# A change to a kernel

A Trainium2 kernel in raw Bass. Each change is traced through the code before it is run; then its result is given, and at the end why.

## The inputs

From the reference program:

~~~python
D_MODEL = 1024
BATCH = 1
SEQ = 256
DEPTH = 2
GRID_W = 64
CTX_LEN = 256
HEAD_DIM = 64
A_HEADS = 8
A_KV_HEADS = 2
B_HEADS = 8
NB_KH_MAX = 8
NB_KW = 16
C_HEADS = 16
C_KV_HEADS = 2
C_WINDOW = 128
Q_BLOCK = 128
D_FF = 2816
CONV_W = 3
ROPE_THETA = 10000.0
LN_EPS = 1e-5
RMS_EPS = 1e-6
NEG = -1e30
DN_ALPHA = (2 * DEPTH) ** 0.25
DN_BETA = (8 * DEPTH) ** -0.25
N_EVEN = (DEPTH + 1) // 2
N_ODD = DEPTH // 2
A_Q = A_HEADS * HEAD_DIM
A_KV = A_KV_HEADS * HEAD_DIM
B_W = B_HEADS * HEAD_DIM
EVEN_IN = A_Q + 2 * A_KV + 3 * B_W
EVEN_MIX = A_Q + B_W
C_Q = C_HEADS * HEAD_DIM
C_KV = C_KV_HEADS * HEAD_DIM
ODD_IN = C_Q + 2 * C_KV
ODD_MIX = C_Q
EPS = 1e-6
CONV_CH = 512
CONV_WIDTH = 31
N_HEADS = 8
V_DIM = 2 * HEAD_DIM
QK_W = N_HEADS * 2 * HEAD_DIM
ATTN_W = N_HEADS * V_DIM
ROPE_BASE = 10000.0
POOL_CH = 512
POOL_WINDOWS = (2, 4, 8, 16)
POOL_GROUP = POOL_CH // len(POOL_WINDOWS)
N_BRANCH = 3
D_FF_2 = -(-(8 * D_MODEL) // (3 * 256)) * 256
N_MOD = 6
COL_A = 0
def setup_inputs(seed=0):
    out = dict(first_inputs(seed))
    for name, value in second_inputs(seed + 1).items():
        if name != "x":
            out[name + "_2"] = value
    return out
def setup_inputs(seed=0):
    import zlib
    import numpy as np
    out = dict(_drawn_inputs(seed))
    spreads = {}
    factors = {'ctx': 4.601,
     'ada_b': 5.574,
     'ev_q_gain': 8.0,
     'ev_k_gain': 8.0,
     'ev_rpb': 8.0,
     'od_sink': 8.0,
     'ffn_conv_b': 8.0,
     'g_pre_mix_2': 6.291,
     'g_post_mix_2': 6.661,
     'b_gate_2': 8.0,
     'conv_b_2': 8.0,
     'conv_ln_g_2': 8.0,
     'conv_ln_b_2': 8.0,
     'lam_q1_2': 8.0,
     'lam_k1_2': 8.0,
     'lam_q2_2': 3.695,
     'lam_k2_2': 4.314,
     'subln_g_2': 8.0,
     'g_pre_ffn_2': 5.025,
     'g_post_ffn_2': 7.005}
    for name, (base, spread) in spreads.items():
        noise = np.random.default_rng([zlib.crc32(name.encode()), seed]).standard_normal(out[name].shape)
        drawn = base * np.exp(spread * noise) if base else spread * noise
        out[name] = __import__('jax').numpy.asarray(drawn.astype(out[name].dtype))
    for name, factor in factors.items():
        out[name] = (out[name] * factor).astype(out[name].dtype)
    return out
~~~

## The kernel

This version passes the check below. Parts that the changes do not touch are left out, as marked.

~~~python
from contextlib import ExitStack
import math
import numpy as np
import concourse.bass as bass
from concourse import mybir
F32 = mybir.dt.float32
F32R = mybir.dt.float32r
ALU = mybir.AluOpType
ACT = mybir.ActivationFunctionType
AX_X = mybir.AxisListType.X
P = 128
D = 1024
KC = D // P
S = 256
TOK = 2 * S
TT = TOK // P
HD = 64
# ... lines 18 to 36 left out
    at, out = 0, {}
# ... lines 38 to 54 left out
    def __init__(self, name, groups, tiles, n, emptied, kind="features", halved=True, source=None, first=0, skip=0):
        self.name, self.groups, self.tiles, self.n, self.kind, self.halved = name, groups, tiles, n, kind, halved
        self.emptied = emptied if isinstance(emptied, tuple) else (emptied, emptied)
        self.per = len(tiles)
        self.source, self.first, self.skip = source or name, first, skip
# ... lines 60 to 66 left out
def plan_linears():
# ... lines 68 to 116 left out
    slab, emptied, last, half = 0, {"scalar": 0, "vector": 0}, {i: None for i in (0, 1, 4, 5)}, 0
# ... lines 118 to 120 left out
        L.empty0 = dict(emptied)
        L.before = [last[i] for i in ((0, 1, 4, 5) if L.kind == "values" else (L.bank, L.bank + 1))]
# ... lines 123 to 135 left out
SPARE, WIDE = 11, 14
def plan_spare():
    order, loads = {}, {}
    uses, last = [0] * (SPARE + WIDE), [0] * (SPARE + WIDE)
    for first, slots, start, parts, places in ((0, SPARE, 8, ("1_1_0",), [("mix1_0", g, 3) for g in (4, 5, 6)] + [("mix1_0", 7, 2), ("up1_0", 3, 5)]),
                          (0, SPARE, 8, ("2_1_0", "2_1_1"), [("merge_0", g, 1) for g in (5, 6, 7)] +
                           [("out_0", g, 2) for g in (4, 5, 6, 7)] + [("up2_0", 3, 21)]),
                          (SPARE, WIDE, 0, ("2_1_2",), [("branch_1", 3, WIDE), ("up2_1", 3, 2)])):
# ... lines 144 to 154 left out
def build(nc, T):
    LIN, ORDER = plan_linears()
    SPARE_ORDER, SPARE_LOADS = plan_spare()
    ctx = ExitStack()
    with ctx:
        def sem(name):
            return ctx.enter_context(nc.semaphore(name))
        bank = [ctx.enter_context(nc.psum_tensor(f"bank{i}", [P, 512], F32)) for i in range(8)]
        where = [-(-nc.sbuf_base // 32) * 32]
        def region(words):
            at = where[0]
            where[0] += -(-4 * words // 32) * 32
            return at
        def view(name, at, words, dt=F32):
            return nc.alloc_sbuf_tensor_at(name, [P, words], dt, offset=at)
        def sb(name, words):
            return view(name, region(words), words)
        R_H, R_L = region(KC * TOK), region(KC * TOK)
        R_1, R_2, R_C = region(24 * TOK), region(24 * TOK), region(8 * TOK)
        R_W, R_WH = region(RING * SLAB * P), region(RING * SLAB * P)
        X_ = sb("x", KC * TOK)
        BIG = view("big", R_1, 24 * TOK)
        QK_ = view("qk", R_2, 16 * TOK)
        VT_ = view("v_tokens", R_2 + 4 * 16 * TOK, TT * D)
        HF = view("h_space", R_H, KC * TOK)
# ... lines 180 to 186 stand in the diff
        mod = sb("mod", 4 * 96)
        mods = sb("mod_derived", 2 * 4 * 16)
        cvec = sb("cvec", 32)
        padded = sb("cvec_padded", NPADDED)
        pick = sb("pick", 16)
        small = sb("small", 16)
        nsink = sb("minus_sink", 16)
        NS = 32
        smax = sb("smax", NS)
        ssum = sb("ssum", NS)
        srec = sb("srec", NS)
        ssink = sb("ssink", NS)
        assert where[0] <= nc.sbuf_usable_end
        HH_, HL_ = view("h_high", R_H, KC * TOK, F32R), view("h_low", R_L, KC * TOK, F32R)
# ... lines 201 to 212 stand in the diff
        spare = view("spare_slabs", R_1, SPARE * SLAB * P)
        SPARES = [spare[:, i * SLAB * P:(i + 1) * SLAB * P].rearrange("p (q n) -> p q n", q=4) for i in range(SPARE)]
        SPARES += [t[:, 4 * i:4 * i + 4, S:TOK] for t, count in ((G, 6), (QK, 2), (X, 2), (O, 2), (SC, 2)) for i in range(count)]
        VALUES1 = [SC[:, i, :] for i in range(2)]
        ROOT = [RS_[:, :], TMP_[:, 0:TOK]]
# ... lines 218 to 223 left out
        PW = S + 2 * POOL_PAD
        PADS = BIG[:, 0:12 * PW]
        PP = PADS[:, 0:8 * PW].rearrange("p (c s n) -> p c s n", c=4, s=2)
# ... lines 227 to 246 left out
        def vcol(layer, at, n=1):
# ... lines 248 to 257 left out
        emptied = {"scalar": sem("banks_emptied_by_scalar"), "vector": sem("banks_emptied_by_vector")}
# ... lines 259 to 277 left out
        rope_mm = sem("rope_product_done")
        rope_done = sem("rope_chunk_done")
        hsq_ready, hsum_done, hroot_ready, hnorm_done = sem("head_square"), sem("head_sum"), sem("head_root"), sem("head_norm")
        sc_done, nm_ready, ex_ready, pr_ready = sem("scores_done"), sem("max_ready"), sem("exp_ready"), sem("probs_ready")
# ... lines 282 to 287 stand in the diff
        lam_ready, lam_exp = sem("lam_ready"), sem("lam_exp")
        sub_sq, sub_root, sub_inverse = sem("subln_square"), sem("subln_root"), sem("subln_inverse")
        diagonal_ready, head_turned = sem("head_diagonal_ready"), sem("head_turned_and_scaled")
        out_sem = sem("out_stored")
# ... lines 292 to 367 left out
                    group(At(L, g, g % L.step, None))
        def begin(L, ahead, slabs=range(AHEAD_SLABS)):
            for k in slabs:
# ... lines 371 to 376 stand in the diff
                for qt in tiles:
                    keys = slice(0, TOK) if qt < 2 else slice(S, TOK)
                    k0 = keys.start // P
                    v0 = vcols + (0 if shared else c * P)
                    halves = [slice(HD * i, HD * i + HD) for i in range(2)]
                    out.append(dict(
                        subs=[(G[rows, qchunk + c, qt * P:(qt + 1) * P], G[rows, kchunk + (0 if shared else c), keys])
                              for rows in halves],
                        T=keys.stop - keys.start, diff=False, sink=c if sink else None,
                        masks=None if qt >= 2 or mask is None else [mask(2 * c + i, qt) for i in range(2)],
                        v=[[VT[:, k0 + t, v0 + HD * i:v0 + HD * i + HD] for t in range((keys.stop - keys.start) // P)]
                           for i in range(2)],
                        rows=halves, out=O[:, chunk0 + c, qt * P:(qt + 1) * P]))
            return out
        def units_diff(tiles):
            out = []
            for h in range(8):
                for qt in tiles:
                    keys = slice(0, TOK) if qt < 2 else slice(S, TOK)
                    k0 = keys.start // P
                    subs = [(QK[HD * i:HD * i + HD, h, qt * P:(qt + 1) * P], QK[HD * i:HD * i + HD, 8 + h, keys])
                            for i in range(2)]
                    out.append(dict(subs=subs, T=keys.stop - keys.start, masks=None, diff=True, sink=None,
                                    v=[[VT[:, k0 + t, h * P:(h + 1) * P] for t in range((keys.stop - keys.start) // P)]],
                                    rows=[slice(0, P)], out=O[:, h, qt * P:(qt + 1) * P]))
            return out
        def pairs_of_heads(qchunk, kchunk, chunk0, vcols, tiles, mask, sink, shared):
            out = []
            for c in range(8 if sink else 4):
                for qt in tiles:
# ... lines 407 to 416 stand in the diff
                        rows=halves, out=O[:, chunk0 + c, qt * P:(qt + 2) * P]))
            return out
        def pairs_of_maps(tiles):
            out = []
            for h in range(8):
                for qt in tiles:
# ... lines 423 to 430 stand in the diff
        class Steps:
            def __init__(self, pairs, diff, beside, shares):
                self.pairs, self.diff, self.beside = pairs, diff, beside
                self.sets = 1 if diff else 2
                self.scores = DIFF_SCORES if diff else PAIR_SCORES
                self.probt = STEP_DIFF_PROBT if diff else STEP_PROBT
                self.tiles, self.first, self.owner = [], [], []
                for j, pair in enumerate(pairs):
                    uses = [(0,), (1,)] if pair["T"] == TOK else [(0, 1)]
# ... lines 440 to 457 left out
        BESIDE = {"block1": ("1_0_1", "1_0_2", "1_1_1"), "window": ("2_0_0", "1_1_2"),
                  "diff_0": ("2_0_1", "2_0_2"), "diff_1": ()}
        STEPS = {
            "block1": Steps(pairs_of_heads(0, 4, 0, 0, (0, 2), None, False, True) +
                            pairs_of_heads(5, 9, 4, P, (0, 2), lambda h, qt: BIAS[:, h, qt, :], False, False),
                            False, BESIDE["block1"], [3] + [3, 3, 3, 4] + [3, 3, 3, 3, 4] * 2),
            "diff_0": Steps(pairs_of_maps((0, 2)), True, BESIDE["diff_0"], [0] + [2, 2, 2, 2, 2, 3, 3] * 2),
        }
        ATT = {
# ... lines 467 to 494 left out
        for share, last in zip(TAP_SHARE, CONV_DONE):
# ... lines 496 to 541 left out
        def _(pe):
            n = Tally()
            def linear(name, rhs, waits=(), extra=None, arriving=None, between=None):
# ... lines 545 to 559 left out
                def tile(at, j, i, kc):
# ... lines 561 to 563 left out
                    first, last = kc == 0, j == L.per - 1 and i == tiles - 1
# ... lines 565 to 584 left out
                def group(at):
                    opening = arriving is not None and isinstance(at.g, int) and at.g < 2
                    if opening and name not in ("merge_1", "up1_1", "glu_1") and L.per == 1 and L.groups > 1:
                        if at.g == 1:
                            return
                        pair = [At(L, g, g, None) for g in range(2)]
# ... lines 591 to 633 left out
            def mod_turn(name):
                space = MODS[name][1]
                n["rows"] += 1
                pe.wait_ge(rows_copied, n["rows"])
# ... lines 638 to 672 left out
            def row_stat(first, w, rows, b):
# ... lines 674 to 677 left out
                pe.wait_ge(row_ready, rows)
                pe.matmul(bank[b][:, 0:w], ONES, X[:, KC - 1, cols], start=False, stop=True).then_inc(stat_done, 1)
            def square_stat(name, sq, b):
# ... lines 681 to 684 left out
                pe.wait_ge(emptied["scalar"], L.empty0["scalar"] + KC)
                quarter_sum(b, L.n, sq[:, KC - 1, 0:L.n], False, True).then_inc(stat_done, 1)
            def rope(chunk, after):
                n["rope"] += 1
                pe.wait_ge(*after)
                if n["rope"] > 2:
                    pe.wait_ge(rope_done, n["rope"] - 2)
                pe.matmul(bank[2 + n["rope"] % 2][:, 0:S], ROT, chunk, start=True, stop=True).then_inc(rope_mm, 1)
            def value_turn(src, last, tiles):
                n["value"] += 1
                j = n["value"]
                pe.wait_ge(emptied["scalar"], last)
# ... lines 697 to 701 left out
            def values_by_token(name, spaces, beside=None):
                L = LIN[name]
                at, tiles = L.empty0["scalar"], L.n // P
                def extra(g):
                    if g:
                        value_turn(spaces[(g - 1) % 2], at + g, tiles)
                    if beside is not None:
                        beside(g)
                linear(name, of_h(L.n, L.first), extra=extra)
                value_turn(spaces[(L.groups - 1) % 2], at + L.groups, tiles)
            def values_beside(name, between):
                L = LIN[name]
                for f in range(L.groups):
# ... lines 715 to 718 left out
                    for j in range(L.per):
# ... lines 720 to 722 left out
                        for k in range(2):
                            kc, cols = 2 * j + k, slice(k * P, k * P + P)
                            first, last = kc == 0, kc == KC - 1
# ... lines 726 to 732 left out
            def modulation_beside(A, first, last):
                for k in range(first, last):
                    if k and k % 16 == 0:
                        pe.wait_ge(rows_copied, n["rows"] + k // 16)
                    mod_slab(A.beside[k // 16], k % 16)
            def attend_steps(name):
                A = STEPS[name]
                e0, t0, u0 = n["sub"], n["turned"], n["unit"]
# ... lines 741 to 755 stand in the diff
                            k = A.sets * s + i - (2 - A.sets)
                            pe.wait_ge(pr_ready, t0 + k + 1)
                            if k >= 2:
# ... lines 759 to 763 left out
                def values(j):
                    pair, uses = A.pairs[j], A.of(j)
# ... lines 766 to 768 left out
                    last = pair["T"] // P - 1
# ... lines 770 to 797 left out
            def attend(name):
                units, beside = ATT[name], BESIDE[name]
# ... lines 800 to 804 left out
                def scores(u):
                    if u >= 2:
                        pe.wait_ge(ex_ready, j0 + 2 * u - 2)
                    for i, (q, k) in enumerate(units[u]["subs"]):
                        pe.matmul(banks[(2 * u + i) % 4][:, 0:units[u]["T"]], q, k, start=True, stop=True).then_inc(sc_done, 1)
# ... lines 810 to 819 left out
                def values(u):
# ... lines 821 to 824 left out
                    last = unit["T"] // P - 1
# ... lines 826 to 835 left out
                for u in range(len(units)):
                    if u + AHEAD < len(units):
                        scores(u + AHEAD)
                    for k in range(mods_until(units, slabs, u), mods_until(units, slabs, u + 1)):
                        if k and k % 16 == 0:
                            pe.wait_ge(rows_copied, n["rows"] + k // 16)
# ... lines 842 to 891 left out
            for l in range(2):
                w = TOK if l == 0 else S
                if l == 0:
                    def head_norm(g):
                        j = g - 2
                        if 0 <= j < 5:
# ... lines 898 to 900 left out
                            pe.matmul(bank[6 + j % 2][:, :], HEADS, QK[:, 8 + j, :], start=True, stop=True).then_inc(hsum_done, 1)
# ... lines 902 to 909 left out
                    pe.wait_ge(rope_done, n["rope"])
                    attend_steps("block1")
                else:
# ... lines 913 to 920 left out
                    pe.wait_ge(rope_done, n["rope"])
# ... lines 922 to 925 left out
                pe.wait_ge(rows_copied, n["rows"] + len(parts))
# ... lines 927 to 977 left out
            for l in range(2):
# ... lines 979 to 991 left out
                pe.wait_ge(emptied["scalar"], g4.empty0["scalar"] + 4)
                (attend, attend_steps)[l == 0](f"diff_{l}")
                pe.wait_ge(o_ready, n["unit"])
                beside = BESIDE[f"diff_{l}"]
                halves = chunk_ready()[0][1]
                def head(g):
                    if g == 0:
                        pe.wait_ge(h_ready, halves)
                        pe.wait_ge(rows_copied, n["rows"] + len(beside))
# ... lines 1001 to 1029 left out
                part = ("2_1_0", "2_1_2")[l]
# ... lines 1031 to 1062 left out
        def _(act):
            n = Tally()
            def ahead(what):
# ... lines 1066 to 1070 left out
                nc.scalar.copy(wh[:, cols], raw[:, cols]).then_inc(high_ready, 1)
# ... lines 1072 to 1088 left out
            def values_by_token(name, spaces, beside=None, between=None):
                L = LIN[name]
                tiles, first = L.n // P, L.first // P
                def turned(c):
                    n["value"] += 1
                    act.wait_ge(value_turned, n["value"])
                    src = bank[4 + n["value"] % 2][:, 0:L.n].rearrange("p (t d) -> p t d", t=tiles)
                    nc.scalar.copy(VT[:, first:first + tiles, c * P:(c + 1) * P], src).then_inc(value_copied, 1)
                def one(at):
                    act.wait_ge(slab_done, at.full())
                    nc.scalar.copy(spaces[at.g % 2][:, 0:L.n], bank[at.u % 2][:, 0:L.n]).then_inc(emptied["scalar"], 1)
                    if beside is not None:
                        beside(at.g)
                    if at.g:
                        turned(at.g - 1)
                products(name, one, between)
                turned(L.groups - 1)
# ... lines 1106 to 1113 left out
            def full(at, summed_too=True):
                act.wait_ge(slab_done, at.full())
                if side_by_side(at):
                    nc.scalar.copy(TMP[:, at.u % 2, S:TOK], bank[at.u % 2][:, S:TOK]).then_inc(moved, 1)
                    if summed_too:
                        act.wait_ge(summed, at.g + (SUMS[at.L.name] - 1))
            def mod_copy(name):
# ... lines 1121 to 1127 left out
                nc.scalar.copy(space[:, 0:256], bank[b][:, 0:256]).then_inc(rows_copied, 1)
# ... lines 1129 to 1159 left out
            def high(dst, src, count, w, ready=None):
                for c in range(count):
# ... lines 1162 to 1164 left out
                    nc.scalar.copy(dst(c)[:, 0:w], src(c)[:, 0:w]).then_inc(hh_ready, 1)
            def high_out(c):
                w = TOK if n["layer"] == 0 else S
                nc.scalar.copy(OH[:, c, 0:w], O[:, c, 0:w]).then_inc(hh_ready, 1)
            def modulate(l, k, kind, shift, ns, rooted, L=None, before=None):
                mine = range(ns) if rooted else range(ns - 1)
                for step in range(KC + 2):
# ... lines 1172 to 1191 left out
                    if c >= 0:
# ... lines 1193 to 1198 left out
                        nc.scalar.copy(HH[:, c, 0:ns * S], O[:, c, 0:ns * S]).then_inc(hh_ready, 1)
# ... lines 1200 to 1224 left out
            def high_modulated(c, s):
# ... lines 1226 to 1228 left out
                nc.scalar.copy(HH[:, c, cols], O[:, c, cols]).then_inc(hh_ready, 1)
# ... lines 1230 to 1235 left out
            def half_seam(chunks, s):
# ... lines 1237 to 1240 left out
                for c in chunks:
                    if c in BY_POOL:
                        n["t"] += 1
                        act.wait_ge(t_ready, n["t"])
                        nc.scalar.copy(HH[:, c, cols], O[:, c, cols]).then_inc(hh_ready, 1)
# ... lines 1246 to 1287 left out
            def first_norm():
# ... lines 1289 to 1294 left out
                def high_normed(c):
# ... lines 1296 to 1300 left out
                    nc.scalar.copy(HH[:, c, :], O[:, c, :]).then_inc(hh_ready, 1)
                for c in range(KC):
# ... lines 1303 to 1307 left out
                                                   scale=MDS[:, 0, 2, c, s:s + 1], bias=MDS[:, 0, 3, c, s:s + 1])
                    ins.then_inc(half_ready, 1)
                    if c == 0:
                        high_normed(0)
# ... lines 1312 to 1318 stand in the diff
                    pair = A.pairs[j]
                    w = pair["T"]
                    for s, tiles in A.of(j):
# ... lines 1322 to 1335 left out
                def copy(j):
                    for s, _ in A.of(j):
                        for i in range(A.sets):
                            k = A.sets * s + i
                            act.wait_ge(tr_done, t0 + k + 1)
                            if k >= len(A.probt):
                                act.wait_ge(pv_done, u0 + A.owner[(k - len(A.probt)) // A.sets] + 1)
                            nc.scalar.copy(A.probt[k % len(A.probt)], bank[5 + k % 2][:, :]).then_inc(pt_ready, 1)
                exps(0)
                for j in range(A.count):
# ... lines 1346 to 1349 left out
                    if not A.diff and j == A.count - 1:
                        begin(LIN["mix1_0"], ahead, (0,))
                    copy(j)
                    if not A.diff and j + 1 < A.count:
                        exps(j + 1)
                    part = A.copied(j + 1)
                    if part is not None:
                        mod_copy(part)
                    c = chunk_left(j - 3)
# ... lines 1359 to 1364 stand in the diff
            def attend(name, finish, vl=0):
                units, beside = ATT[name], BESIDE[name]
                diff = units[0]["diff"]
                sets = 1 if diff else 2
                banks, probt = (DIFF_SCORES, PROBT) if diff else (PAIR_SCORES, PAIR_PROBT)
                copied = {next(u for u in range(len(units)) if mods_until(units, 16 * len(beside), u) >= 16 * (i + 1)): part
                          for i, part in enumerate(beside[:-1])}
# ... lines 1372 to 1386 left out
                def copy(u):
                    w = units[u]["T"]
                    for i in range(sets):
                        k = sets * u + i
                        act.wait_ge(tr_done, t0 + k + 1)
                        if u >= 2:
                            act.wait_ge(pv_done, u0 + u - 1)
                        nc.scalar.copy(probt[k % len(probt)][:, 0:w], bank[5 + k % 2][:, 0:w]).then_inc(pt_ready, 1)
# ... lines 1395 to 1425 left out
            for l in range(2):
                w, ns = (TOK, 2) if l == 0 else (S, 1)
                n["layer"] = l
                if l == 0:
                    modulate(0, 0, 0, 0, 2, False, LIN["ev_qk"])
                    def head_norm(g):
                        j = g - 1
                        if 0 <= j < 5:
                            act.wait_ge(emptied["scalar"], LIN["ev_qk"].empty0["scalar"] + g)
                            nc.scalar.activation(QK[:, 8 + j, :], G[:, j, :], ACT.Square).then_inc(hsq_ready, 1)
                        j = g - 3
                        if 0 <= j < 5:
                            act.wait_ge(hsum_done, j + 1)
                            if j:
# ... lines 1440 to 1448 stand in the diff
                    values_by_token("od_v", VALUES1)
                    for c in range(KC):
                        gain_after(1, 0, c)
                    def high_and_ctx(c):
                        high_out(c)
# ... lines 1454 to 1483 left out
                def high_last(f, u, count):
                    act.wait_ge(prod_ready, count)
                    nc.scalar.copy(FH[:, bass.ds(f - 1, 1), 0:w], SC[:, u:u + 1, 0:w]).then_inc(fh_ready, 1)
# ... lines 1487 to 1563 left out
            for l in range(2):
# ... lines 1565 to 1606 left out
                def high_branch(first):
                    for c in range(first, first + 4):
                        nc.scalar.copy(HH[:, c, 0:w], SC[:, c, 0:w]).then_inc(hh_ready, 1)
# ... lines 1610 to 1612 left out
                act.wait_ge(emptied["scalar"], LIN[f"group_{l}"].empty0["scalar"] + 4)
# ... lines 1614 to 1637 left out
                def merged(c):
                    act.wait_ge(merge_step, n["merge"] + 8 + c + 1)
                    nc.scalar.copy(HH[:, c, 0:w], G[:, c, 0:w]).then_inc(hh_ready, 1)
# ... lines 1641 to 1645 left out
                for c in range(KC):
                    act.wait_ge(x_ready, X_READS + 24 * l + c + 1)
                    nc.scalar.activation(QK[:, 8 + c, 0:w], X[:, c, 0:w], ACT.Square).then_inc(sq_ready, 1)
# ... lines 1649 to 1655 left out
                def high_hidden(f, u, count):
                    act.wait_ge(emptied["vector"], count)
                    nc.scalar.copy(FH[:, bass.ds(f - 1, 1), 0:w], SC[:, u:u + 1, 0:w]).then_inc(fh_ready, 1)
# ... lines 1659 to 1688 left out
        def _(dve):
# ... lines 1690 to 1692 left out
            def ahead(what):
# ... lines 1694 to 1698 left out
                v.tensor_tensor(wl[:, cols], raw[:, cols], wh[:, cols].bitcast(F32), ALU.subtract).then_inc(low_ready, 1)
# ... lines 1700 to 1705 left out
            def mod_store(name):
# ... lines 1707 to 1713 left out
                rows = slice(16 * i, 16 * i + 16)
# ... lines 1715 to 1741 left out
            def low(dst, src, highs, count, w):
                for c in range(count):
                    n["hh"] += 1
                    dve.wait_ge(hh_ready, n["hh"])
                    v.tensor_tensor(dst(c)[:, 0:w], src(c)[:, 0:w], highs(c)[:, 0:w].bitcast(F32),
                                    ALU.subtract).then_inc(h_ready, 1)
            def modulate(l, k, kind, shift, ns, rooted, L=None, before=None):
                lag = 2 if before is not None else 0
                w = ns * S
                for step in range(KC + lag + 2):
# ... lines 1752 to 1769 left out
                    if c >= 0:
# ... lines 1771 to 1773 left out
                        v.tensor_tensor(lows, O[:, c, 0:w], HH[:, c, 0:w].bitcast(F32),
                                        ALU.subtract).then_inc(h_ready, 1)
# ... lines 1776 to 1806 left out
            def normed_seam(first, s):
# ... lines 1808 to 1810 left out
                for c in range(first, first + 4):
                    v.tensor_tensor(X[:, c, cols], X[:, c, cols], RS_[:, cols], ALU.mult).then_inc(norm_ready, 1)
# ... lines 1813 to 1848 left out
            def inverse_quarters(w):
# ... lines 1850 to 1853 left out
                v.reciprocal(RS_[:, 0:w // 4], RS_[:, 0:w // 4]).then_inc(inverse_ready, 1)
                dve.wait_ge(spread_done, n["spread"])
            def scaled(c, s):
                cols = slice(s * S, s * S + S)
                v.tensor_tensor(O[:, c, cols], X[:, c, cols], RS_[:, cols], ALU.mult).then_inc(t_ready, 1)
            def low_modulated(c, s):
# ... lines 1860 to 1862 left out
                v.tensor_tensor(HL[:, c, cols], O[:, c, cols], HH[:, c, cols].bitcast(F32), ALU.subtract).then_inc(h_ready, 1)
            def normed(buf, chunks, w):
                for c in range(chunks):
                    v.tensor_tensor(buf[:, c, 0:w], buf[:, c, 0:w], RS_[:, 0:w], ALU.mult).then_inc(norm_ready, 1)
                n["norm"] += chunks
            def post_norm(l, k, y, chunks, s):
# ... lines 1869 to 1871 left out
                for i, c in enumerate(chunks):
                    own.wait(own.n - len(chunks) + 1 + i)
# ... lines 1874 to 1895 left out
            def rope(chunk):
# ... lines 1897 to 1899 left out
                own.inc(v.tensor_tensor(t, bank[2 + n["rope"] % 2][:, 0:S], SIN, ALU.mult))
                own.link(v.tensor_tensor(chunk, chunk, COS, ALU.mult))
                v.tensor_tensor(chunk, chunk, t, ALU.add).then_inc(rope_done, 1)
# ... lines 1903 to 1909 stand in the diff
                    pair = A.pairs[j]
                    for s, tiles in A.of(j)[uses]:
                        for i in range(2):
                            dve.wait_ge(sc_done, e0 + 2 * s + i + 1)
                            sc, at = A.scores[(2 * s + i) % 4], (4 * j + 2 * i + tiles[0]) % NS
                            if pair["masks"] is not None:
                                own.link(v.tensor_tensor(sc[:, 0:S], sc[:, 0:S], pair["masks"][tiles[0]][i], ALU.add))
# ... lines 1917 to 1919 left out
                def normalise(j):
                    pair = A.pairs[j]
# ... lines 1922 to 1955 left out
                for j in range(A.count):
# ... lines 1957 to 1960 left out
                        store(j - 2)
                    if j + 1 < A.count:
                        maxima(j + 1, slice(1, 2) if A.diff else slice(0, 2))
# ... lines 1964 to 1969 stand in the diff
                        begin(LIN[opens], ahead, (0,))
                store(A.count - 2)
                store(A.count - 1)
                n["sub"] += 2 * A.uses
                n["unit"] += A.count
                if opens is not None:
                    begin(LIN[opens], ahead, (1,))
                dve.wait_ge(o_ready, n["unit"])
            def attend(name, lam=None, finish=None, opens=None):
# ... lines 1979 to 1981 left out
                def maxima(u):
                    unit = units[u]
                    w = unit["T"]
                    for i in range(2):
                        j = 2 * u + i
                        dve.wait_ge(sc_done, j0 + j + 1)
# ... lines 1988 to 2068 left out
            for l in range(2):
                w, ns = (TOK, 2) if l == 0 else (S, 1)
                n["layer"] = l
                if l == 0:
                    modulate(0, 0, 0, 0, 2, False, LIN["ev_qk"])
                    def head_norm(at):
                        j = at.g - 3
                        if 0 <= j < 5:
                            gain = small[:, 13:14] if j < 4 else vcol(0, V1["k_gain"])
                            dve.wait_ge(hroot_ready, j + 1)
                            own.link(v.reciprocal(RS_[:, :], RS_[:, :]))
                            v.scalar_tensor_tensor(G[:, j, :], G[:, j, :], gain, RS_[:, :], ALU.mult,
                                                   ALU.mult).then_inc(hnorm_done, 1)
                        j = at.g - 8
                        if 0 <= j < 5:
                            rope(G[:, j, 0:S])
# ... lines 2085 to 2097 stand in the diff
                            rope(G[:, j, 0:S])
                    products("od_q", between=seam_od)
                    n["x"] += KC
# ... lines 2101 to 2103 left out
                    attend("window", finish=low_out, opens="mix1_1")
                for c in range(6, KC):
                    low_out(c)
                def ctx_normed(g):
                    if g == 0:
# ... lines 2109 to 2111 left out
                        v.reciprocal(RS_[:, S:TOK], RS_[:, S:TOK]).then_inc(ctx_inverse, 1)
# ... lines 2113 to 2132 left out
                def low_last(f, u, count):
                    dve.wait_ge(fh_ready, count)
                    v.tensor_tensor(f_low(f - 1), SC[:, u:u + 1, 0:w],
                                    FH[:, bass.ds(f - 1, 1), 0:w].bitcast(F32), ALU.subtract).then_inc(hid_ready, 1)
# ... lines 2137 to 2190 left out
            def bridge(i, s):
                if i == 2:
                    inverse(S, first=s * S)
                elif i == 11:
# ... lines 2195 to 2198 left out
                    v.reciprocal(RS_[:, cols], RS_[:, cols]).then_inc(seam_inverse, 1)
# ... lines 2200 to 2207 left out
            for l in range(2):
# ... lines 2209 to 2223 left out
                def first_tap(c):
                    dve.wait_ge(emptied["vector"], LIN[f"glu_{l}"].empty0["vector"] + c + 1)
# ... lines 2226 to 2255 left out
                dve.wait_ge(rope_done, n["rope"])
# ... lines 2257 to 2301 left out
                def low_head(h):
                    n["hh"] += 1
                    dve.wait_ge(hh_ready, n["hh"])
                    v.scalar_tensor_tensor(OH[:, 8 + h, 0:w], bank[2 + h % 2][:, 0:w], small[:, 12:13],
                                           OH[:, h, 0:w].bitcast(F32), ALU.mult, ALU.subtract).then_inc(h_ready, 1)
# ... lines 2307 to 2391 left out
        def _(pool):
# ... lines 2393 to 2508 left out
            for l in range(2):
# ... lines 2510 to 2513 left out
                for i in range(4):
                    pool.wait_ge(emptied["scalar"], L.empty0["scalar"] + i + 1)
                    src, width, last = PP[:, i, 0:ns, :], PW, 1
                    for d in range(i + 1):
# ... lines 2518 to 2520 left out
                        src, last = dst, 2 * last
# ... lines 2522 to 2623 left out
        for i, first in enumerate(GATES):
# ... lines 2625 to 2660 left out
    first = np.clip(col - 8, 0, GRID_W - 16)
# ... lines 2662 to 2676 left out
~~~

## The check

Each version is built for the chip and then run in the instruction-level simulator with its race detector on. The run must end, and the outputs must be finite and agree with the reference within bounds. A version can fail by a data race, a semaphore race, a deadlock, NaN or inf, wrong values, a read of memory that it has not written, or a refusal by the build. The simulator fills memory that was never written with NaN and refuses most reads of bytes that still belong to an earlier tile. The race detector takes semaphore waits and drains, with what follows from them, as order. Queue order serves between TensorE's matmuls and transposes, except in the row-tile case below; on another engine it does not order a compute instruction's write after an earlier compute instruction's read, whatever the distance. It also counts as data races, when nothing orders them, two engines on one PSUM bank and 32-partition quadrant, reads included; two matmuls from different row tiles of one tiling mode into one bank and quadrant; and two Pool instructions in which different Q7 cores both read or both write the same 16 partitions, the cores being counted from each operand's start partition. A wait on an engine's compute instruction covers its earlier compute instructions. Most reads of SBUF or PSUM bytes last written under another tensor's name are refused, padding included.

## Change 1, to the kernel above

~~~diff
--- before.py
+++ after.py
@@ -180,7 +180,8 @@
         LF = view("l_space", R_L, KC * TOK)
         SC_ = view("conv_space", R_C, 8 * TOK)
         TMP_ = sb("tmp", 2 * TOK)
-        RS_ = sb("rstd", TOK)
+        R_R = region(TOK)
+        RS_ = view("rstd", R_R, TOK)
         raw = view("ring", R_W, RING * SLAB * P)
         vec = sb("vec", 2 * NV)
         con = sb("con", NCONST)
@@ -201,12 +202,13 @@
         FH_, FL_ = view("f_high", R_1, FC * TOK, F32R), view("f_low", R_2, FC * TOK, F32R)
         OHL = view("o_halves", R_2, 16 * TOK, F32R)
         CL_ = view("conv_low", R_C, 8 * TOK, F32R)
+        GL_, RSH = view("heads_low", R_1, 24 * TOK, F32R), view("rstd_as_high", R_R, TOK, F32R)
         wh, wl = view("w_high", R_WH, RING * SLAB * P, F32R), view("w_low", R_W, RING * SLAB * P, F32R)
         def chunks(t, c):
             return t[:, :].rearrange("p (c n) -> p c n", c=c)
         X, QK, G, SC = chunks(X_, KC), chunks(QK_, 16), chunks(BIG, 24), chunks(SC_, 8)
         HH, HL, FH, FL, OH = chunks(HH_, KC), chunks(HL_, KC), chunks(FH_, FC), chunks(FL_, FC), chunks(OHL, 16)
-        HS, O, CL = chunks(HF, KC), chunks(LF, KC), chunks(CL_, 8)
+        HS, O, CL, GL = chunks(HF, KC), chunks(LF, KC), chunks(CL_, 8), chunks(GL_, 24)
         CV, PM = SC[:, 0:4, :], SC[:, 4:8, :]
         TMP = chunks(TMP_, 2)
         FIRST = view("first_slabs", R_1, 16 * SLAB * P)
@@ -282,6 +284,7 @@
         tr_done, pt_ready, pv_done, o_ready = sem("probs_turned"), sem("turned_copied"), sem("pv_done"), sem("o_ready")
         sig_ready, tap_ready = sem("sigmoid_ready"), sem("conv_centre_ready")
         hid_ready = sem("hidden_ready")
+        heads_high, heads_low = sem("head_chunk_high_ready"), sem("head_chunk_both_halves_ready")
         conv_ready = sem("conv_ready")
         pad_ready, pool_ready = sem("pads_ready"), sem("pooled_ready")
         bias_ready = sem("bias_ready")
@@ -371,6 +374,12 @@
                 ahead((At(L, k // L.per, k // L.per, None), k % L.per))
         def streams(ap, ns):
             return ap.rearrange("p (s n) -> p s n", s=ns)
+        HEADS_ORDER = (0, 4, 1, 2, 3, 5, 9, 6, 10, 7, 11, 8, 12)
+        HEADS_HIGH = {0: OH[:, 4, :], 1: OH[:, 5, :], 2: OH[:, 6, :], 3: OH[:, 7, :], 4: OH[:, 12, :],
+                      5: HL[:, 5, :], 9: HL[:, 6, :], 6: HL[:, 7, :], 10: OH[:, 13, :], 7: OH[:, 14, :], 11: OH[:, 15, :],
+                      8: GL[:, 21, :], 12: RSH[:, :]}
+        def halved_product(q_high, q_low, k_high, k_low):
+            return [(q_high, k_high), (q_high, k_low), (q_low, k_high)]
         def units_pair(qchunk, kchunk, chunk0, vcols, tiles, mask, sink, shared):
             out = []
             for c in range(8 if sink else 4):
@@ -407,10 +416,13 @@
                     keys = slice(0, TOK) if qt < 2 else slice(S, TOK)
                     count, k0 = (keys.stop - keys.start) // P, keys.start // P
                     v0 = vcols + (0 if shared else c * P)
+                    q, k = qchunk + c, kchunk + (0 if shared else c)
                     halves = [slice(HD * i, HD * i + HD) for i in range(2)]
                     out.append(dict(
-                        subs=[[(G[rows, qchunk + c, t * P:(t + 1) * P], G[rows, kchunk + (0 if shared else c), keys])
+                        subs=[[halved_product(HEADS_HIGH[q][rows, t * P:(t + 1) * P], GL[rows, q, t * P:(t + 1) * P],
+                                              HEADS_HIGH[k][rows, keys], GL[rows, k, keys])
                                for rows in halves] for t in (qt, qt + 1)],
+                        needs=max(HEADS_ORDER.index(q), HEADS_ORDER.index(k)) + 1,
                         T=count * P, sink=c if sink else None,
                         masks=None if qt >= 2 or mask is None else [[mask(2 * c + i, t) for i in range(2)] for t in (qt, qt + 1)],
                         v=[[VT[:, k0 + t, v0 + HD * i:v0 + HD * i + HD] for t in range(count)] for i in range(2)],
@@ -423,8 +435,8 @@
                     keys = slice(0, TOK) if qt < 2 else slice(S, TOK)
                     count, k0 = (keys.stop - keys.start) // P, keys.start // P
                     out.append(dict(
-                        subs=[[(QK[HD * i:HD * i + HD, h, t * P:(t + 1) * P], QK[HD * i:HD * i + HD, 8 + h, keys])
-                               for i in range(2)] for t in (qt, qt + 1)],
+                        subs=[[[(QK[HD * i:HD * i + HD, h, t * P:(t + 1) * P], QK[HD * i:HD * i + HD, 8 + h, keys])]
+                               for i in range(2)] for t in (qt, qt + 1)], needs=None,
                         T=count * P, masks=None, sink=None, v=[[VT[:, k0 + t, h * P:(h + 1) * P] for t in range(count)]],
                         rows=[slice(0, P)], out=O[:, h, qt * P:(qt + 2) * P]))
             return out
@@ -741,15 +753,21 @@
                 def scores(j):
                     pair = A.pairs[j]
                     w = pair["T"]
+                    if pair["needs"] is not None:
+                        pe.wait_ge(heads_low, pair["needs"])
                     for s, tiles in A.of(j):
                         if s >= 2:
                             pe.wait_ge(ex_ready, e0 + 2 * s - 2)
                         for x in tiles:
                             first = tiles.index(x) * w
-                            for i, (q, k) in enumerate(pair["subs"][x]):
-                                ins = pe.matmul(A.scores[(2 * s + i) % 4][:, first:first + w], q, k, start=True, stop=True)
-                                if x == tiles[-1]:
-                                    ins.then_inc(sc_done, 1)
+                            last = len(pair["subs"][x][0]) - 1
+                            for part in range(last + 1):
+                                for i in range(2):
+                                    q, k = pair["subs"][x][i][part]
+                                    ins = pe.matmul(A.scores[(2 * s + i) % 4][:, first:first + w], q, k, start=part == 0,
+                                                    stop=part == last)
+                                    if x == tiles[-1] and part == last:
+                                        ins.then_inc(sc_done, 1)
                 def turn(j):
                     for s, _ in A.of(j):
                         for i in range(2 - A.sets, 2):
@@ -1312,7 +1330,7 @@
                     elif c > 1:
                         high_normed(c - 1)
                 high_normed(KC - 1)
-            def attend_steps(name, finish):
+            def attend_steps(name, finish, beside=None):
                 A = STEPS[name]
                 m0, t0, u0 = n["sub"], n["turned"], n["unit"]
                 def exps(j):
@@ -1359,6 +1377,8 @@
                     if c is not None:
                         act.wait_ge(o_ready, u0 + j - 2)
                         finish(c)
+                    if beside is not None:
+                        beside(j)
                 n["sub"] += 2 * A.uses
                 n["turned"] += A.sets * A.uses
                 n["unit"] += A.count
@@ -1440,9 +1460,15 @@
                                 act.wait_ge(hnorm_done, j)
                             nc.scalar.activation(RS_[:, :], bank[6 + j % 2][:, :], ACT.Sqrt, scale=1.0 / HD,
                                                  bias=small[:, 1:2]).then_inc(hroot_ready, 1)
+                    def head_high(i):
+                        j = HEADS_ORDER[i]
+                        if j < 5:
+                            act.wait_ge(rope_done, j + 1)
+                        nc.scalar.copy(HEADS_HIGH[j], G[:, j, :]).then_inc(heads_high, 1)
                     copies("ev_qk", lambda at: G[:, at.g, :], lambda g: 5 <= g < 9, after=head_norm)
-                    values_by_token("ev_v", VALUES1)
-                    attend_steps("block1", high_out)
+                    act.wait_ge(emptied["scalar"], LIN["ev_qk"].empty0["scalar"] + 13)
+                    values_by_token("ev_v", VALUES1, head_high)
+                    attend_steps("block1", high_out, lambda j: head_high(5 + j) if j < 8 else None)
                 else:
                     copies("od_q", lambda at: G[:, at.g + 1, 0:S], lambda g: True, after=seam_od_after, between=seam_od)
                     copies("od_k", lambda at: G[:, at.g, :])
@@ -1903,7 +1929,7 @@
             def low_out(c):
                 w = TOK if n["layer"] == 0 else S
                 low(lambda _: OH[:, 8 + c, :], lambda _: O[:, c, :], lambda _: OH[:, c, :], 1, w)
-            def attend_steps(name, lam=None, finish=None, opens=None):
+            def attend_steps(name, lam=None, finish=None, opens=None, beside=None):
                 A = STEPS[name]
                 e0, u0 = n["sub"], n["unit"]
                 def maxima(j, uses=slice(None)):
@@ -1964,6 +1990,8 @@
                     c = chunk_left(j - 4)
                     if finish is not None and c is not None:
                         finish(c)
+                    if beside is not None:
+                        beside(j)
                     if j == BRANCH_FROM.get(name):
                         begin(LIN["branch" + name[4:]], ahead)
                     if opens is not None and j == A.count - 1:
@@ -2085,13 +2113,20 @@
                     products("ev_qk", head_norm)
                     dve.wait_ge(bias_in, 16 * (8 * 4))
                     dve.wait_ge(mask_in, 32)
+                    def head_low(i):
+                        j = HEADS_ORDER[i]
+                        dve.wait_ge(heads_high, i + 1)
+                        v.tensor_tensor(GL[:, j, :], G[:, j, :], HEADS_HIGH[j].bitcast(F32), ALU.subtract).then_inc(heads_low, 1)
                     def bias_masked(at):
+                        if at.g:
+                            head_low(at.g - 1)
                         for h in range(2 * at.g, min(2 * at.g + 2, 8)):
                             v.tensor_tensor(BIAS[:, h, :, :], BIAS[:, h, :, :], MASKB, ALU.add).then_inc(bias_ready, 1)
                     products("ev_v", bias_masked)
                     dve.wait_ge(bias_ready, 8)
                     dve.wait_ge(rope_done, n["rope"])
-                    attend_steps("block1", finish=low_out, opens="mix1_0")
+                    head_low(4)
+                    attend_steps("block1", finish=low_out, opens="mix1_0", beside=lambda j: head_low(4 + j) if 0 < j < 9 else None)
                 else:
                     def turn_chunks(chunks):
                         for j in chunks:
~~~

### Trace

1. Hunks in order.
- `RS_` becomes a view over region `R_R`.
- F32R aliases are added: `GL` over R_1 and `RSH` over `R_R`.
- Semaphores `heads_high` and `heads_low` are added.
- `HEADS_ORDER`, `HEADS_HIGH` and `halved_product` are added.
- `pairs_of_heads` gives three (q, k) parts per half and a `needs` count. `pairs_of_maps` wraps its one part in a list.
- PE `scores` waits on `heads_low` and loops over parts.
- ACT and DVE `attend_steps` gain `beside`.
- ACT gains `head_high` and a wait for `empty0 + 13`. DVE gains `head_low`.

2. Space. `region(TOK)` takes the same 2048 bytes that `sb("rstd", TOK)` took, at the same point. `GL`, `RSH` and the rest are aliases, so SBUF use does not grow.

3. Counts. `ev_v` has (128+512)/128 = 5 groups. ACT therefore issues `head_high(0..4)` there and `head_high(5..12)` at j=0..7, 13 in all. DVE issues `head_low(0..3)` at g=1..4, then `head_low(4)`, then 5..12 at j=1..8, also 13. Each `head_low(i)` waits for `i + 1` on a semaphore raised by one engine in one order. No other increment can meet those waits.

4. Is G[:, j] final when it is split? For j<5 ACT waits for `rope_done, j + 1`. DVE does the head norm of j before rope j, and a wait on its instruction covers earlier ones. `HEADS_ORDER` puts chunk 4 at i=1, which waits for 5 on `rope_done`. For j≥5, G was copied by ACT itself. The new wait on `empty0 + 13` matches 13 groups of `ev_qk` (chunks 0..12), so those copies have completed. DVE then reads G[:, j] and overwrites it in place as `GL[:, j]`; `heads_high` puts ACT's read before that write. The earlier rope matmul's read of G is behind `rope_mm`, hence behind `rope_done`.

5. Does the early wait block? DVE already has to finish rope 4 in its `ev_qk` hook at g=12, which is before its own `ev_v` hooks. ACT waits for 5 only in `ev_v` group 1, after emptying groups 0 and 1. The PE progress that DVE already demands in `ev_qk` therefore does not depend on this later ACT wait. DVE's `head_low(g-1)` at group g waits for an ACT copy made at group g-1, so it is one group behind.

6. Attention order. `head_low(4+j)` at DVE step j needs `head_high(4+j)`, issued at ACT step j-1. Pairs 0 and 1 need chunks 0 and 4: indices 0 and 1, so `needs` is 2. Pairs 6 and 7 need chunk 3: index 4, so 5. Both are met before or at the `head_low(4)` that precedes the attention. Pair 8 needs 5 and 9: 7, met at DVE step 2. Pair 10 needs 9, met at step 4. Pair 12 needs 11, step 6. Pair 14 needs chunks 8 and 12: 13, step 8. DVE's own `maxima(j+1)` at step j asks only for scores j+1. At step 2 it needs pair 3 (`needs` 4), and at step 8 pair 9 (`needs` 7). No cycle appears. The PE main loop of this function is left out.

7. Buffers, first OH. Chunks 4..7 hold q 0..3, last read by pairs 1, 3, 5 and 7. `high_out(4)` waits for an `o_ready` past pair 9, so those reads are over. OH 12 holds k 4, read until pair 7; `low_out(4)` comes after pair 9. OH 13 holds k 10, read by pairs 10 and 11, and `low_out(5)` follows their output. OH 14 and 15 hold q 7 and k 11, read by pairs 12 and 13; `low_out(6)` and `low_out(7)` come after the final `o_ready` wait.

8. OH 12 before that: the head-norm square of j=4 used QK[:, 12]. `rope_done` 5 follows `hroot_ready` 5, and ACT issued that root after `hsum_done` 5. The PE read is over before the copy.

9. HL 5, 6 and 7 share bytes with O 5, 6 and 7. Their old content is the low half that `ev_v` multiplies. `head_high(5)` comes after `values_by_token`, where ACT waited for `slab_done` of every group. Chunks 5 and 9 in HL 5 and 6 serve pairs 8 and 9, and O 5 is stored from pair 10. Chunk 6 in HL 7 serves pairs 10 and 11, and O 7 is stored from pair 14. A store needs that pair's values product, which PE issues after those scores.

10. G 21 and RS. `RSH` is written at ACT step 7; the last printed reader of RS_, the head norm on DVE, is covered by `rope_done` 5. Its old name is next read only after roots are written again, as far as printed. G 21 lies in words 10752..11263. A slab is 1024 words, since one spare viewed as q=4 parallels 4 chunks of S columns, so the words are in spare slot 10. Could a spare slab land there before pair 15's scores? The gate of those loads, the places of BIAS and MASKB, and the row spaces of `mod_copy` are left out, so no failure is shown.

11. PSUM. For T=512 each tile has its own use; for T=256 two tiles sit at columns 0 and 256 of one bank. Parts go start, middle, stop for each tile, and tile 0's group is complete before tile 1's `start` clears the bank's bits. The Trainium skill's PSUM page says that clearing touches bits, not data, so tile 0 survives. Does alternating i put two row tiles into one bank? i=0 uses partitions 0..63 and i=1 uses 64..127, with score slots `(2 * s + i) % 4`. A slot is used up to 512 columns wide, a full bank, so the two differ, and a slot always gets the same i. `sc_done` rises once per i in order 0, 1, after the last part, as the maxima waits expect.

12. Operands. All three parts pair F32R with F32R; the highs are ACT copies and the lows DVE subtractions written as F32R. Subtraction reads the high through `bitcast(F32)`, as `low` does. high·high + high·low + low·high drops only low·low, so accuracy holds. The diff path has one part: start and stop both true, as before.

13. Weighing: no printed line leads to a fault. The riskiest new access is the high of chunk 8 in G 21, beside BIAS and inside a spare slot, whose load gate is hidden. The tightest printed reuse, HL 5..7 under O, is closed by pair order and the `slab_done` waits. The forecast is a pass, with the remaining doubt on the hidden tenants of G 21, RS and OH 4..7.

Verdict before the run: it passes the check (chance of passing: 75 in 100).

### Result

The version passed the check. It also gave the right result on a Trainium2 chip.

## Why change 1 passed

A near version read memory that it had not written, or went out of bounds:

~~~text
RuntimeError: Attempt to read data for sbuf tensor bigr_82 (id: 39) accessed memory that's potentially conflicting with
  - big_50 (line 169, 
~~~

From that version to this one (the hunks that bear on the fault; 8 others are left out):

~~~diff
--- before.py
+++ after.py
@@ -202,4 +203,5 @@
         OHL = view("o_halves", R_2, 16 * TOK, F32R)
         CL_ = view("conv_low", R_C, 8 * TOK, F32R)
+        GL_, RSH = view("heads_low", R_1, 24 * TOK, F32R), view("rstd_as_high", R_R, TOK, F32R)
         wh, wl = view("w_high", R_WH, RING * SLAB * P, F32R), view("w_low", R_W, RING * SLAB * P, F32R)
         def chunks(t, c):
@@ -207,5 +209,5 @@
         X, QK, G, SC = chunks(X_, KC), chunks(QK_, 16), chunks(BIG, 24), chunks(SC_, 8)
         HH, HL, FH, FL, OH = chunks(HH_, KC), chunks(HL_, KC), chunks(FH_, FC), chunks(FL_, FC), chunks(OHL, 16)
-        HS, O, CL = chunks(HF, KC), chunks(LF, KC), chunks(CL_, 8)
+        HS, O, CL, GL = chunks(HF, KC), chunks(LF, KC), chunks(CL_, 8), chunks(GL_, 24)
         CV, PM = SC[:, 0:4, :], SC[:, 4:8, :]
         TMP = chunks(TMP_, 2)
@@ -372,4 +375,10 @@
         def streams(ap, ns):
             return ap.rearrange("p (s n) -> p s n", s=ns)
+        HEADS_ORDER = (0, 4, 1, 2, 3, 5, 9, 6, 10, 7, 11, 8, 12)
+        HEADS_HIGH = {0: OH[:, 4, :], 1: OH[:, 5, :], 2: OH[:, 6, :], 3: OH[:, 7, :], 4: OH[:, 12, :],
+                      5: HL[:, 5, :], 9: HL[:, 6, :], 6: HL[:, 7, :], 10: OH[:, 13, :], 7: OH[:, 14, :], 11: OH[:, 15, :],
+                      8: GL[:, 21, :], 12: RSH[:, :]}
+        def halved_product(q_high, q_low, k_high, k_low):
+            return [(q_high, k_high), (q_high, k_low), (q_low, k_high)]
         def units_pair(qchunk, kchunk, chunk0, vcols, tiles, mask, sink, shared):
             out = []
@@ -408,8 +417,11 @@
                     count, k0 = (keys.stop - keys.start) // P, keys.start // P
                     v0 = vcols + (0 if shared else c * P)
+                    q, k = qchunk + c, kchunk + (0 if shared else c)
                     halves = [slice(HD * i, HD * i + HD) for i in range(2)]
                     out.append(dict(
-                        subs=[[(GR[rows, qchunk + c, t * P:(t + 1) * P], GR[rows, kchunk + (0 if shared else c), keys])
+                        subs=[[halved_product(HEADS_HIGH[q][rows, t * P:(t + 1) * P], GL[rows, q, t * P:(t + 1) * P],
+                                              HEADS_HIGH[k][rows, keys], GL[rows, k, keys])
                                for rows in halves] for t in (qt, qt + 1)],
+                        needs=max(HEADS_ORDER.index(q), HEADS_ORDER.index(k)) + 1,
                         T=count * P, sink=c if sink else None,
                         masks=None if qt >= 2 or mask is None else [[mask(2 * c + i, t) for i in range(2)] for t in (qt, qt + 1)],
@@ -424,11 +436,9 @@
                     count, k0 = (keys.stop - keys.start) // P, keys.start // P
                     out.append(dict(
-                        subs=[[(QK[HD * i:HD * i + HD, h, t * P:(t + 1) * P], QK[HD * i:HD * i + HD, 8 + h, keys])
-                               for i in range(2)] for t in (qt, qt + 1)],
+                        subs=[[[(QK[HD * i:HD * i + HD, h, t * P:(t + 1) * P], QK[HD * i:HD * i + HD, 8 + h, keys])]
+                               for i in range(2)] for t in (qt, qt + 1)], needs=None,
                         T=count * P, masks=None, sink=None, v=[[VT[:, k0 + t, h * P:(h + 1) * P] for t in range(count)]],
                         rows=[slice(0, P)], out=O[:, h, qt * P:(qt + 2) * P]))
             return out
-        GR_ = view("bigr", R_1, 24 * TOK, F32R)
-        GR = chunks(GR_, 24)
         class Steps:
             def __init__(self, pairs, diff, beside, shares):
@@ -744,4 +754,6 @@
                     pair = A.pairs[j]
                     w = pair["T"]
+                    if pair["needs"] is not None:
+                        pe.wait_ge(heads_low, pair["needs"])
                     for s, tiles in A.of(j):
                         if s >= 2:
@@ -1443,7 +1461,13 @@
                             nc.scalar.activation(RS_[:, :], bank[6 + j % 2][:, :], ACT.Sqrt, scale=1.0 / HD,
                                                  bias=small[:, 1:2]).then_inc(hroot_ready, 1)
+                    def head_high(i):
+                        j = HEADS_ORDER[i]
+                        if j < 5:
+                            act.wait_ge(rope_done, j + 1)
+                        nc.scalar.copy(HEADS_HIGH[j], G[:, j, :]).then_inc(heads_high, 1)
                     copies("ev_qk", lambda at: G[:, at.g, :], lambda g: 5 <= g < 9, after=head_norm)
-                    values_by_token("ev_v", VALUES1)
-                    attend_steps("block1", high_out)
+                    act.wait_ge(emptied["scalar"], LIN["ev_qk"].empty0["scalar"] + 13)
+                    values_by_token("ev_v", VALUES1, head_high)
+                    attend_steps("block1", high_out, lambda j: head_high(5 + j) if j < 8 else None)
                 else:
                     copies("od_q", lambda at: G[:, at.g + 1, 0:S], lambda g: True, after=seam_od_after, between=seam_od)
@@ -2088,5 +2114,11 @@
                     dve.wait_ge(bias_in, 16 * (8 * 4))
                     dve.wait_ge(mask_in, 32)
+                    def head_low(i):
+                        j = HEADS_ORDER[i]
+                        dve.wait_ge(heads_high, i + 1)
+                        v.tensor_tensor(GL[:, j, :], G[:, j, :], HEADS_HIGH[j].bitcast(F32), ALU.subtract).then_inc(heads_low, 1)
                     def bias_masked(at):
+                        if at.g:
+                            head_low(at.g - 1)
                         for h in range(2 * at.g, min(2 * at.g + 2, 8)):
                             v.tensor_tensor(BIAS[:, h, :, :], BIAS[:, h, :, :], MASKB, ALU.add).then_inc(bias_ready, 1)
~~~

The scores are most exposed in what they read. The near version built `GR_ = view("bigr", R_1, 24 * TOK, F32R)` and passed `GR[...]` straight to the matmuls. The printed lines write the head chunks as `G`, named "big", over the same region. The message refuses a read of `bigr_82` because it may conflict with `big_50`. The rule is the check's own: most reads of SBUF or PSUM bytes last written under another tensor's name are refused, and these matmul reads are among them.

This version removes that view. `nc.scalar.copy(HEADS_HIGH[j], G[:, j, :])` writes each high part through the view the matmul later reads: `OH`, `HL`, `GL[:, 21, :]` or `RSH`. `head_low` reads `G[:, j, :]` under its written name, then writes `GL[:, j, :]`, which the matmul reads. `HEADS_HIGH[j].bitcast(F32)` keeps the same tensor.

`pe.wait_ge(heads_low, pair["needs"])` holds the matmuls until both halves exist. `heads_high` puts ACT's read of `G` before DVE overwrites it.

The names are the checker's concern. The near version on a chip: not run. This version gave the right result there.

The trace in hindsight. Steps 3, 4 and 12 carry the pass: producer order and halves written as F32R. Step 12 never asks under which name each byte was last written, the risk the near version shows. One number is false. Step 6 says "it needs pair 3 (`needs` 4)"; pair 3 has q=1 at index 2 and k=4 at index 1, so `needs` is 3, already met by `head_low(4)`. Step 10 rested on left-out load gates and the places of BIAS and MASKB, step 6 on the left-out PE loop, and step 7 on the left-out `chunk_left`. The pass settles these for the simulator's run, and the chip gave the right result.

To carry over. When a change feeds matmuls through a second-dtype view of a region, check that each byte read was last written under that view's name, and that the matmul waits for that write.
